# A change to a kernel

A Trainium2 kernel in raw Bass. Each change is traced through the code before it is run; then its result is given, and at the end why.

## The inputs

From the reference program:

~~~python
D_MODEL = 1024
BATCH = 1
SEQ = 256
DEPTH = 4
CHUNK = 64
Q_BLOCK = 128
HEAD_DIM = 64
FOX_HEADS = D_MODEL // HEAD_DIM
DIFF_HEADS = D_MODEL // (2 * HEAD_DIM)
ROT_DIM = HEAD_DIM // 4
ROPE_THETA = 500000.0
CONV_WIDTH = 31
D_FF = ((8 * D_MODEL // 3 + 127) // 128) * 128
N_MIXERS = 3
N_FOX = (DEPTH + 2) // 3
N_CONV = (DEPTH + 1) // 3
N_DIFF = DEPTH // 3
EPS = 1e-6
kernel_name = 'hybrid_fox_conformer_diffattn_trunk'
~~~

The reference program's inputs, by name, type and shape:

~~~text
x: float32 [1, 256, 1024]
positions: int32 [1, 256]
norm_ffn1: float32 [4, 1024]
norm_mix: float32 [4, 1024]
norm_ffn2: float32 [4, 1024]
ffn1_w_gate: float32 [4, 1024, 2816]
ffn1_w_up: float32 [4, 1024, 2816]
ffn1_w_down: float32 [4, 2816, 1024]
ffn2_w_gate: float32 [4, 1024, 2816]
ffn2_w_up: float32 [4, 1024, 2816]
ffn2_w_down: float32 [4, 2816, 1024]
fox_w_in: float32 [2, 1024, 3088]
fox_b_f: float32 [2, 16]
fox_q_gain: float32 [2, 64]
fox_k_gain: float32 [2, 64]
fox_w_out: float32 [2, 1024, 1024]
conv_w_pw1: float32 [1, 1024, 2048]
conv_b_pw1: float32 [1, 2048]
conv_w_dw: float32 [1, 31, 1024]
conv_b_dw: float32 [1, 1024]
conv_ln_g: float32 [1, 1024]
conv_ln_b: float32 [1, 1024]
conv_w_pw2: float32 [1, 1024, 1024]
conv_b_pw2: float32 [1, 1024]
diff_w_in: float32 [1, 1024, 3072]
diff_q_gain: float32 [1, 64]
diff_k_gain: float32 [1, 64]
diff_lambda_q1: float32 [1, 64]
diff_lambda_k1: float32 [1, 64]
diff_lambda_q2: float32 [1, 64]
diff_lambda_k2: float32 [1, 64]
diff_sub_gain: float32 [1, 128]
diff_w_out: float32 [1, 1024, 1024]
~~~

## The kernel

This version passes the check below. Parts that the changes do not touch are left out, as marked.

~~~python
import math
from contextlib import ExitStack
import concourse.bass as bass
from concourse import mybir
F32 = mybir.dt.float32
F32R = mybir.dt.float32r
I32 = mybir.dt.int32
BF16 = mybir.dt.bfloat16
ALU = mybir.AluOpType
ACT = mybir.ActivationFunctionType
AX = mybir.AxisListType
P = 128
DEPTH = 4
SEQ = 256
D = 1024
KT = D // P
D_FF = ((8 * D // 3 + 127) // 128) * 128
PAIRS = D_FF // 256
HEAD = 64
FOX_HEADS = D // HEAD
GROUPS = D // 256
TAPS = 31
# ... lines 23 to 32 stand in the diff
MASKED = -1e30
ROUND = 1.5 * 2.0 ** 23
TWO_PI_1, TWO_PI_2 = 6.28125, 1.9350051879882812e-3
TWO_PI_3 = 2.0 * math.pi - TWO_PI_1 - TWO_PI_2
MIXERS = ["fox", "conv", "diff"]
PHASES = [k for i in range(DEPTH) for k in ("ffn", MIXERS[i % 3], "ffn")]
BLOCKS = {"ffn": 2 * PAIRS + 4 * len(DOWN), "fox": 4 * GROUPS, "conv": 3 * GROUPS, "diff": 4 * GROUPS}
NORM_COL = 0
PW1_COL = NORM_COL + 3 * DEPTH * KT
DW_B_COL = PW1_COL + 16
LN_G_COL = DW_B_COL + KT
LN_B_COL = LN_G_COL + KT
# ... lines 45 to 51 stand in the diff
    n_blocks = starts[-1]
    def number(i):
        family = {"ffn": ("ffn",), "fox": ("fox", "diff"), "diff": ("fox", "diff"), "conv": ("conv",)}[phases[i]]
        return sum(k in family for k in phases[:i])
    def layer_of(i):
        return i // 3
    with ExitStack() as ctx:
        def sb(name, shape, dt=F32):
            return ctx.enter_context(nc.sbuf_tensor("sb_" + name, shape, dt))
        def sem(name):
            return ctx.enter_context(nc.semaphore(name))
        with ExitStack() as landing:
            raw = landing.enter_context(nc.sbuf_tensor("sb_raw", [P, RING, 2048], F32))
# ... lines 65 to 67 left out
        x_square = sb("x_square", [P, KT, SEQ])
# ... lines 69 to 72 left out
        root = sb("root", [P, SEQ + 2])
        inv_rms = sb("inv_rms", [P, SEQ + 2])
        gate_in = sb("gate_in", [P, 512])
        gate_silu = sb("gate_silu", [P, 512])
        gate_scaled = sb("gate_scaled", [P, 512])
        hidden = sb("hidden", [P, 512])
# ... lines 79 to 88 left out
        ones_bf = sb("ones_bf", [P, P], BF16)
        wide = sb("wide", [P, 4096])
        neg_cum_wide = wide[:, 0:FOX_HEADS * SEQ // 2].bitcast(BF16)
# ... lines 92 to 99 stand in the diff
        chunked = sb("chunked", [P, 384])
        swap = sb("swap", [P, P])
        vec = sb("vec", [P, VEC_COLS])
        vec_rows = wide[:, 2048:2560].rearrange("p (a n) -> p a n", a=4)
        head_rows = wide[0:7, 2560:2560 + P]
        eps = sb("eps", [P, 1])
# ... lines 106 to 109 left out
        pos_int = wide[:, 2688:2944].bitcast(I32)
        pos = wide[:, 2944:3200]
        angle, turns = wide[:, 3200:3456], wide[:, 3456:3712]
# ... lines 113 to 115 left out
        lam_rows = wide[:, 3712:3968].rearrange("p (a n) -> p a n", a=4)
        lam_products = wide[:, 3968:4096].rearrange("p (a n) -> p a n", a=2)
        lam_sums = sb("lam_sums", [P, 2])
        lam_exps = sb("lam_exps", [P, 2])
        lam_gap = sb("lam_gap", [P, 1])
        neg_lam = sb("neg_lam", [P, 1])
        with ExitStack() as during_ffn:
# ... lines 123 to 128 stand in the diff
        qT, kT = sb("qT", [P, 512]), sb("kT", [P, 512])
        v_nat = sb("v_nat", [P, 2, 256])
        scores = [sb(f"scores{i}", [P, 384]) for i in range(2)]
        probsT = [sb(f"probsT{i}", [P, 384]) for i in range(2)]
        neg_max = [sb(f"neg_max{i}", [P, 2]) for i in range(2)]
        inv_sum = [sb(f"inv_sum{i}", [P, 2]) for i in range(2)]
        o_copy, o_square, o_normal = hidden, gate_in, gate_silu
        o_inv = sb("o_inv", [P, 512])
# ... lines 137 to 144 stand in the diff
        names = (
            "x_loaded norm_loaded vec_loaded const_loaded pool_consts dve_consts out_stored "
            "block_done out_bank_done sumsq_done high_ready low_ready "
# ... lines 148 to 151 left out
            "q_sum_done k_sum_done q_normed k_normed q_swapped k_swapped q_cos q_sin k_cos k_sin "
            "q_ready k_ready v_ready v_half_ready scores_done score_added masked exp_ready exp_half "
            "inv_sum_ready probs_ready probs_half probs_turned probsT_ready pv_done o_high_ready o_bank_free "
# ... lines 155 to 166 stand in the diff
        def slot(t, b):
            return t[:, b % RING, :]
        def width(b):
# ... lines 170 to 175 left out
        def out_banks(T):
            return slice(2 * (T % 2), 2 * (T % 2) + 2)
# ... lines 178 to 181 left out
        def over_tokens(row, n=2):
            return row.unsqueeze(1).broadcast_to([P, n, SEQ])
        fox_scale = HEAD ** -0.5
# ... lines 185 to 194 stand in the diff
        block = ctx.enter_context(nc.Block())
        @block.sync
        def _(sp):
            def load(b, src):
                if b >= RING:
                    sp.wait_ge(S["block_done"], b - RING + 1)
                dst = slot(raw, b)[:, 0:width(b)].rearrange("p (k n) -> p k n", k=src.shape[1])
                sp.dma_start(dst, src).then_inc(raw_landed[b % RING], 16)
            def columns(w, at):
                return w[:, bass.ds(at, 256)].rearrange("(k p) n -> p k n", p=P)
            def rows(w, at):
                return w[bass.ds(at, 256), :].rearrange("(f p) n -> p f n", p=P)
            def small_loads():
                at = 0
                for name in ("conv_b_pw1", "conv_b_dw", "conv_ln_g", "conv_ln_b", "conv_b_pw2"):
# ... lines 210 to 219 stand in the diff
                        sp.dma_start(head_rows[r:r + n, HEAD * half:HEAD * half + HEAD], A[name]
                                      ).then_inc(S["vec_loaded"], 16)
                    r += n
                sp.dma_start(head_rows[6:7, :], A["diff_sub_gain"]).then_inc(S["vec_loaded"], 16)
                sp.dma_start(pos_int, A["positions"].broadcast_to([P, SEQ])).then_inc(S["const_loaded"], 16)
                sp.dma_start(fox_bias_rows[:, :], A["fox_b_f"]).then_inc(S["const_loaded"], 16)
# ... lines 226 to 231 stand in the diff
                b, n, layer = starts[i], number(i), layer_of(i)
                if kind == "ffn":
                    which = "ffn1" if i % 3 == 0 else "ffn2"
                    wg, wu, wd = (A[f"{which}_w_{m}"][layer] for m in ("gate", "up", "down"))
                    for p in range(PAIRS):
                        load(b + 2 * p, columns(wg, 256 * p))
                        load(b + 2 * p + 1, columns(wu, 256 * p))
                        if i == 0 and p == 0:
                            small_loads()
                    for T in range(4):
                        for c, (first, last) in enumerate(DOWN):
# ... lines 243 to 253 stand in the diff
                    if kind == "fox":
                        if n:
                            sp.wait_ge(S["gate_w_ready"], which)
                        sp.dma_start(gate_w[:, :, :],
                                     w_in[:, 3 * D:3 * D + FOX_HEADS].rearrange("(k p) n -> p k n", p=P)
                                     ).then_inc(S["gate_w_loaded"], 16)
                    for j in range(GROUPS):
                        for part in range(3):
                            load(b + 3 * j + part, columns(w_in, part * D + 256 * j))
                    for j in range(GROUPS):
                        load(b + 3 * GROUPS + j, rows(w_out, 256 * j))
            for T in range(4):
                for tt in range(2):
                    sp.wait_ge(S["token_tile_1_copied" if tt else "token_tile_0_copied"], T + 1)
                    cols = slice(T * 256, (T + 1) * 256)
                    sp.dma_start(out[0, tt * P:(tt + 1) * P, cols], by_token[tt][:, cols]
                                 ).then_inc(S["out_stored"], 16)
            sp.wait_ge(S["out_stored"], 128)
        @block.gpsimd
        def _(pool):
            zero = [ident, ones_heads, swap, causal, chunked]
            for t in zero:
# ... lines 276 to 284 stand in the diff
                                   channel_multiplier=1).then_inc(S["pool_consts"], 1)
                pool.wait_ge(S["pool_consts"], done + 1)
                pool.memset(chunked[0:HEAD, at + HEAD:at + P], MASKED).then_inc(S["pool_consts"], 1)
                pool.wait_ge(S["pool_consts"], done + 2)
                done += 2
            for m in range(2):
                r = slice(HEAD * m, HEAD * m + HEAD)
                pool.memset(ones_heads[r, r], 1.0).then_inc(S["pool_consts"], 1)
                pool.wait_ge(S["pool_consts"], done + 1 + m)
            def fold_squares(i):
                c, total, two = 7 * i, square_sum[:, :], square_pair[:, :]
                def add(dst, a, b):
                    pool.tensor_tensor(dst, a, b, ALU.add).then_inc(S["square_folded"], 1)
# ... lines 298 to 300 left out
                add(total, x_square[:, 0, :], x_square[:, 1, :])
                for T in (1, 2, 3):
                    pool.wait_ge(S["xsq_ready"], 4 * i + T + 1)
                    add(two, x_square[:, 2 * T, :], x_square[:, 2 * T + 1, :])
                    pool.wait_ge(S["square_folded"], c + 2 * T)
                    add(total, total, two)
                    if T < 3:
                        pool.wait_ge(S["square_folded"], c + 2 * T + 1)
            def spread_cums(w):
                pool.wait_ge(S["cum_parts_ready"], w + 1)
                shape = [P, 4, SEQ]
                for g in range(GROUPS):
                    heads = slice(4 * g, 4 * g + 4)
# ... lines 314 to 329 stand in the diff
                    spread_cums(i // 9)
# ... lines 331 to 341 stand in the diff
            for kind, name in enumerate(("norm_ffn1", "norm_mix", "norm_ffn2")):
                act.dma_start(vec_rows[32 * kind:32 * kind + 32, 0, :], rows_of(A[name])).then_inc(S["norm_loaded"], 16)
            def split_high(b):
                if b >= n_blocks:
                    return
                act.wait_ge(raw_landed[b % RING], 16 * (b // RING + 1))
                act.activation(slot(w_high, b)[:, 0:width(b)], slot(raw, b)[:, 0:width(b)], ACT.Copy
                               ).then_inc(S["high_ready"], 1)
            def high_and_square(i, T):
                col = NORM_COL + (i % 3) * DEPTH * KT + layer_of(i) * KT
# ... lines 352 to 357 left out
            def boundary(i):
# ... lines 359 to 367 left out
                width = SEQ + 2 if phases[i] in ("fox", "diff") else SEQ
# ... lines 369 to 371 left out
                act.activation(root[:, 0:width], bank[3 if phases[i] == "ffn" else 7][:, 0:width], ACT.Sqrt,
                               scale=1.0 / D, bias=eps[:, :]).then_inc(S["root_ready"], 1)
# ... lines 374 to 382 left out
            def ffn(i):
# ... lines 384 to 389 left out
                def silu(p):
                    act.wait_ge(S["gate_in_ready"], PAIRS * f + p + 1)
                    act.activation(gate_silu[:, :], gate_in[:, :], ACT.Silu).then_inc(S["silu_ready"], 1)
# ... lines 393 to 413 left out
            def attention(i):
                a, b, fox = number(i), starts[i], phases[i] == "fox"
                w = i // 9
                def inverse(x, g, u):
# ... lines 418 to 424 left out
                    act.activation(buf[:, :], buf[:, :], ACT.Exp, scale=-0.5).then_inc(S[x + "_inv_ready"], 1)
# ... lines 426 to 536 left out
                else:
# ... lines 538 to 550 left out
                    split_high(e + 4)
# ... lines 552 to 554 left out
                    split_high(e + 5)
            def conv(i):
                b = starts[i]
                for j in range(GROUPS):
                    split_high(b + 2 * j + 2)
                    split_high(b + 2 * j + 3)
                    act.wait_ge(S["conv_g_ready"], j + 1)
                    for m in range(2):
# ... lines 563 to 579 stand in the diff
                    act.wait_ge(S["ln_scaled"], T + 1)
                    for t in (2 * T, 2 * T + 1):
                        act.activation(ln_work[:, t, :], y_conv[:, t, :], ACT.Silu,
                                       scale=vec[:, LN_G_COL + t:LN_G_COL + t + 1],
                                       bias=vec[:, LN_B_COL + t:LN_B_COL + t + 1]).then_inc(S["ln_silu"], 1)
# ... lines 585 to 592 stand in the diff
                boundary(i)
                {"ffn": ffn, "fox": attention, "diff": attention, "conv": conv}[kind](i)
            for T in range(4):
                act.wait_ge(S["final_turned"], 2 * T + 2)
# ... lines 597 to 599 left out
        def _(dve):
            def split_low(b):
                if b >= n_blocks:
                    return
                dve.wait_ge(S["high_ready"], b + 1)
                dve.tensor_tensor(slot(w_low, b)[:, 0:width(b)], slot(raw, b)[:, 0:width(b)],
                                  slot(w_high, b)[:, 0:width(b)].bitcast(F32), ALU.subtract
                                  ).then_inc(S["low_ready"], 1)
# ... lines 608 to 614 left out
            def update_x(i, T):
# ... lines 616 to 627 left out
                elif phases[i - 1] == "ffn":
                    sums = banks[:, out_banks(T), :]
                    dve.scalar_tensor_tensor(xT[:, 2 * T:2 * T + 2, :], sums[:, :, SEQ:], 0.5,
                                             xT[:, 2 * T:2 * T + 2, :], ALU.mult, ALU.add).then_inc(S["x_half"], 1)
                    dve.wait_ge(S["x_half"], 4 * sum(k == "ffn" for k in phases[:i - 1]) + T + 1)
                    dve.scalar_tensor_tensor(xT[:, 2 * T:2 * T + 2, :], sums[:, :, 0:SEQ], 0.5,
                                             xT[:, 2 * T:2 * T + 2, :], ALU.mult, ALU.add).then_inc(S["x_ready"], 1)
                else:
                    dve.tensor_tensor(xT[:, 2 * T:2 * T + 2, :], pair(bank[T][:, :]), xT[:, 2 * T:2 * T + 2, :],
                                      ALU.add).then_inc(S["x_ready"], 1)
            def x_lows(i, T):
                col = NORM_COL + (i % 3) * DEPTH * KT + layer_of(i) * KT
# ... lines 640 to 644 left out
            def boundary(i):
                col = NORM_COL + (i % 3) * DEPTH * KT + layer_of(i) * KT
# ... lines 647 to 666 left out
                width = SEQ + 2 if phases[i] in ("fox", "diff") else SEQ
                dve.wait_ge(S["root_ready"], i + 1)
                dve.reciprocal(inv_rms[:, 0:width], root[:, 0:width]).then_inc(S["inv_rms_ready"], 1)
                dve.wait_ge(S["inv_rms_ready"], i + 1)
            def before_tables():
# ... lines 672 to 675 left out
                dve.tensor_reduce(lam_sums[:, :], lam_products, AX.X, ALU.add).then_inc(S["lam_step"], 1)
                dve.wait_ge(S["vec_turned"], 1)
                dve.tensor_copy(rope_cols[:, :], bank[6][:, ROPE_AT:ROPE_AT + 3]).then_inc(S["rope_step"], 1)
                dve.tensor_copy(pos, pos_int).then_inc(S["rope_step"], 1)
                dve.wait_ge(S["rope_step"], 2)
                dve.tensor_scalar(angle[:, :], pos, rope_cols[:, 0:1], None, ALU.mult).then_inc(S["rope_step"], 1)
                dve.wait_ge(S["rope_step"], 3)
                dve.tensor_scalar(turns[:, :], angle[:, :], 1.0 / (2.0 * math.pi), ROUND, ALU.mult, ALU.add
# ... lines 684 to 686 left out
                for n, part in enumerate((TWO_PI_1, TWO_PI_2, TWO_PI_3)):
                    dve.wait_ge(S["rope_step"], 5 + n)
                    dve.scalar_tensor_tensor(angle[:, :], turns[:, :], -part, angle[:, :], ALU.mult, ALU.add
                                             ).then_inc(S["rope_step"], 1)
                dve.wait_ge(S["rope_step"], 8)
# ... lines 692 to 698 stand in the diff
                for col, n, scale in ((HEAD_COL, 2, fox_scale), (HEAD_COL + 4, 1, fox_scale),
                                      (HEAD_COL + 6, 1, 1.0 - lambda_init)):
                    dve.tensor_scalar(vec[:, col:col + n], vec[:, col:col + n], scale, None, ALU.mult
                                      ).then_inc(S["vec_copied"], 1)
                dve.tensor_copy(fox_bias[:, :], bank[6][0:FOX_HEADS, BIAS_AT:BIAS_AT + 2]).then_inc(S["rope_step"], 1)
            def after_tables():
# ... lines 705 to 708 left out
                dve.tensor_scalar(neg_lam[:, :], lam_gap[:, :], -lambda_init, None, ALU.add).then_inc(S["lam_step"], 1)
                dve.tensor_scalar(not_rotated[:, :], rope_cols[:, 2:3], -1.0, 1.0, ALU.mult, ALU.add
                                  ).then_inc(S["rope_step"], 1)
                dve.wait_ge(S["act_rope_step"], 3)
                dve.tensor_scalar(sinT[:, :], sinT[:, :], rope_cols[:, 1:2], None, ALU.mult).then_inc(S["rope_step"], 1)
# ... lines 714 to 719 left out
            def ffn(i):
                b, f = starts[i], number(i)
                def gate(p):
# ... lines 723 to 725 left out
                    dve.tensor_tensor(gate_part[:, :, :], banks[:, at:at + 2, 0:SEQ], gate_part[:, :, :],
                                      ALU.add).then_inc(S["gate_sum_ready"], 1)
                    dve.wait_ge(S["gate_sum_ready"], c)
                    dve.tensor_tensor(pair(gate_in[:, :]), gate_part[:, :, :], over_tokens(inv_rms[:, 0:SEQ]),
                                      ALU.mult).then_inc(S["gate_in_ready"], 1)
                def scaled(p):
                    dve.wait_ge(S["silu_ready"], PAIRS * f + p + 1)
                    dve.tensor_tensor(pair(gate_scaled[:, :]), pair(gate_silu[:, :]), over_tokens(inv_rms[:, 0:SEQ]),
                                      ALU.mult).then_inc(S["gate_scaled_ready"], 1)
                def up(p):
# ... lines 736 to 738 left out
                    dve.tensor_tensor(up_part[:, :, :], banks[:, at:at + 2, 0:SEQ], up_part[:, :, :],
                                      ALU.add).then_inc(S["up_sum_ready"], 1)
# ... lines 741 to 775 left out
            def attention(i):
# ... lines 777 to 787 left out
                def normed(x, j, u):
# ... lines 789 to 792 left out
                    dve.scalar_tensor_tensor(dst[:, :], raw_[:, :], vec[:, gain[x]:gain[x] + 1], inv[:, :],
                                             ALU.mult, ALU.mult).then_inc(S[x + ready], 1)
# ... lines 795 to 805 left out
                def rotary_sum(x, j, u):
# ... lines 807 to 809 left out
                    dve.tensor_tensor(fin[:, :], x_cos[:, :], x_sin[:, :], ALU.add).then_inc(S[x + "_ready"], 1)
                def mask_and_max(m, g, u):
# ... lines 812 to 815 left out
                    for qb, cols in parts:
                        if fox:
                            cq = neg_cum_q[:, bass.ds(u * 4 + (FOX_HEADS * qb + 4 * g + m), 1)]
                            dve.scalar_tensor_tensor(s[:, cols], src[:, cols], cq, causal[:, cols],
                                                     ALU.subtract, ALU.add).then_inc(S["score_added"], 1)
# ... lines 821 to 837 left out
                def combine(h, g, u):
# ... lines 839 to 843 left out
                    for qb, cols in enumerate((slice(0, P), slice(P, 384))):
                        dve.tensor_scalar(scores[0][:, cols], scores[0][:, cols], inv_sum[0][:, qb:qb + 1], None,
                                          ALU.mult).then_inc(S["probs_half"], 1)
# ... lines 847 to 862 left out
                def o_normalised(g, u):
                    dve.wait_ge(S["o_inv_ready"], g + u + 1)
                    dve.scalar_tensor_tensor(o_normal[:, :], o_copy[:, :], vec[:, HEAD_COL + 6:HEAD_COL + 7],
                                             o_inv[:, :], ALU.mult, ALU.mult).then_inc(S["o_normed"], 1)
# ... lines 867 to 884 left out
                def split_cum():
# ... lines 886 to 888 left out
                    if w:
                        dve.wait_ge(S["neg_cum_ready"], GROUPS * w)
                    for c in range(3):
                        rows = slice(32 * c, 32 * c + FOX_HEADS)
                        dve.tensor_copy(cum_part[:, :], neg_cumT[:, :]).then_inc(S["cum_split_step"], 1)
                        dve.wait_ge(S["cum_split_step"], 7 * w + 3 * c + 1)
                        ins = dve.tensor_copy(cum_parts[rows, :], cum_part[:, :])
                        if c < 2:
                            ins.then_inc(S["cum_split_step"], 1)
                            dve.tensor_tensor(neg_cumT[:, :], neg_cumT[:, :], cum_part[:, :], ALU.subtract
                                              ).then_inc(S["cum_split_step"], 1)
                            dve.wait_ge(S["cum_split_step"], 7 * w + 3 * c + 3)
                        else:
                            ins.then_inc(S["cum_parts_ready"], 1)
# ... lines 903 to 987 left out
                else:
# ... lines 989 to 995 left out
                    split_low(e + 2)
# ... lines 997 to 999 left out
                    split_low(e + 3)
                    split_low(e + 4)
                    o_normalised(g, 0)
                    o_part(g, 0)
# ... lines 1004 to 1034 stand in the diff
                                      over_tokens(inv_rms[:, 0:SEQ]), ALU.mult).then_inc(S["conv_g_ready"], 1)
                    dve.wait_ge(S["conv_a_ready"], j + 1)
# ... lines 1037 to 1064 stand in the diff
                dve.reciprocal(ln_inv[:, :], root[:, 0:SEQ]).then_inc(S["ln_inv_ready"], 1)
                dve.wait_ge(S["ln_inv_ready"], 1)
                for T in range(4):
                    dve.tensor_tensor(y_conv[:, 2 * T:2 * T + 2, :], y_conv[:, 2 * T:2 * T + 2, :],
                                      over_tokens(ln_inv[:, :]), ALU.mult).then_inc(S["ln_scaled"], 1)
                for T in range(4):
                    dve.wait_ge(S["o_high_ready"], o_before[i] + T + 1)
# ... lines 1072 to 1079 stand in the diff
            dve.wait_ge(S["dve_consts"], 3)
            half = ROT // 2
            per_head = rope_rows[:, :, :].rearrange("o r (h a c) -> o r h a c", h=2, c=half)
            for c in range(half):
                dve.memset(per_head[:, 0, :, 0:2, c], ROPE_THETA ** (-2.0 * c / ROT)).then_inc(S["dve_consts"], 1)
            dve.memset(per_head[:, 1, :, 0, :], -1.0).then_inc(S["dve_consts"], 1)
            dve.memset(per_head[:, 1, :, 1, :], 1.0).then_inc(S["dve_consts"], 1)
            dve.memset(per_head[:, 2, :, 0:2, :], 1.0).then_inc(S["dve_consts"], 1)
            dve.memset(row_sum[0][:, :], 1.0).then_inc(S["o_bank_free"], 1)
            dve.memset(cum_parts[:, :], 0.0).then_inc(S["dve_consts"], 1)
            dve.memset(ones_bf[:, :], 1.0).then_inc(S["dve_consts"], 1)
            dve.memset(head_of_row[:, :], 0.0).then_inc(S["dve_consts"], 1)
            dve.wait_ge(S["pool_consts"], N_POOL_CONSTS)
            for h in range(2):
                for c in range(2):
                    dve.tensor_copy(swap[:, HEAD * h + half * c:HEAD * h + half * (c + 1)],
                                    ident[:, HEAD * h + half * (1 - c):HEAD * h + half * (2 - c)]
                                    ).then_inc(S["dve_consts"], 1)
            dve.wait_ge(S["dve_consts"], 21)
            for c in range(3):
# ... lines 1100 to 1105 stand in the diff
            dve.wait_ge(S["norm_copied"], 1)
            for i, kind in enumerate(phases):
                boundary(i)
# ... lines 1109 to 1113 left out
        def _(pe):
            def three_passes(dst, s_high, s_low, m_high, m_low, first, last, loose=False):
                pe.matmul(dst, s_high, m_high, start=first, stop=False, skip_group_check=loose)
                pe.matmul(dst, s_high, m_low, start=False, stop=False, skip_group_check=loose)
# ... lines 1118 to 1183 left out
            def final_turn(T):
# ... lines 1185 to 1190 left out
                for tt in range(2):
                    for n in range(2):
                        ins = pe.transpose(bank[4 + 2 * (T % 2) + tt][:, n * P:(n + 1) * P],
# ... lines 1194 to 1204 stand in the diff
                pe.transpose(bank[6][0:FOX_HEADS, BIAS_AT:BIAS_AT + 2], fox_bias_rows[:, :], ident[0:2, 0:2])
                for r in range(3):
                    ins = pe.matmul(bank[6][:, ROPE_AT + r:ROPE_AT + r + 1], rope_rows[:, r, :], ones[0:1, 0:1],
# ... lines 1208 to 1263 left out
            def attention(i):
# ... lines 1265 to 1267 left out
                def score_pair(r, g, u):
                    c = 16 * a + 4 * g + 2 * r + 4 * u
                    if r == 0:
                        pe.wait_ge(S["q_ready"], 4 * a + g + u + 1)
                        pe.wait_ge(S["k_ready"], 4 * a + g + u + 1)
                        if fox:
                            pe.wait_ge(S["neg_cum_ready"], GROUPS * w + g + u + 1)
# ... lines 1275 to 1279 left out
                    for qb, cols, keys in parts:
                        for m in range(2):
                            rows = slice(HEAD * m, HEAD * m + HEAD)
# ... lines 1283 to 1287 left out
                    if fox:
                        for m in range(2):
                            at = u * (4 * SEQ) + (4 * g + 2 * r + m) * SEQ
                            for qb, cols, keys in parts:
                                ins = pe.matmul(bank[4 + m][:, cols], ones_bf[:, :],
                                                neg_cum_wide[:, bass.ds(at, keys)], start=False, stop=True,
                                                skip_group_check=True)
# ... lines 1295 to 1433 left out
                if fox:
# ... lines 1435 to 1438 left out
                    pe.wait_ge(S["v_ready"], 4 * a + GROUPS)
# ... lines 1440 to 1453 left out
                else:
# ... lines 1455 to 1458 left out
                    pe.wait_ge(S["v_ready"], 4 * a + GROUPS)
# ... lines 1460 to 1472 left out
            def conv(i):
                b = starts[i]
                for j in range(2 * GROUPS):
                    if j == 0:
                        first_block(i, bank[0])
                        continue
                    wait_block(b + j)
                    if j >= 4:
# ... lines 1481 to 1509 stand in the diff
                    rows_block(b + 2 * GROUPS + n, o_high[:, 2 * n:2 * n + 2, :], o_low[:, 2 * n:2 * n + 2, :],
                               n == 0, n == GROUPS - 1)
            pe.wait_ge(S["pool_consts"], N_POOL_CONSTS)
            pe.wait_ge(S["dve_consts"], DVE_CONSTS)
            pe.wait_ge(S["norm_loaded"], 16 * 3)
            pe.transpose(bank[6][:, NORM_AT:NORM_AT + 96], vec_rows[0:96, 0, :], ident[0:96, 0:96]
# ... lines 1516 to 1548 left out
~~~

## The check

Each version is built for the chip and then run in the instruction-level simulator with its race detector on. The run must end, and the outputs must be finite and agree with the reference within bounds. A version can fail by a data race, a semaphore race, a deadlock, NaN or inf, wrong values, a read of memory that it has not written, or a refusal by the build. The simulator fills memory that was never written with NaN and refuses most reads of bytes that still belong to an earlier tile.

## Change 1, to the kernel above

~~~diff
--- before.py
+++ after.py
@@ -23,10 +23,10 @@
 ROT = HEAD // 4
 ROPE_THETA = 500000.0
 EPS = 1e-6
-PE_BANK = {4: 7, 5: 4, 6: 5, 7: 6}
-SHARED, SHARED_TAPS = 4, 26
-TAP_CHUNKS = [(t, k0, n) for t in PE_BANK
-              for k0, n in ((0, 16), (16, (SHARED_TAPS if t == SHARED else TAPS) - 16))]
+SHIFTS, LANE = 4, P // 4
+ROUNDS = -(-TAPS // SHIFTS)
+WINDOW = SEQ + SHIFTS * (ROUNDS - 1)
+PADDED = WINDOW + SHIFTS - 1
 RING = 5
 FF_TILES = D_FF // P
 DOWN = [(0, 8), (8, 16), (16, FF_TILES)]
@@ -45,7 +45,7 @@
 PW2_COL = LN_B_COL + KT
 HEAD_COL = PW2_COL + KT
 DW_COL = HEAD_COL + 7
-VEC_COLS = DW_COL + TAPS * KT
+VEC_COLS = DW_COL + ROUNDS * KT * SHIFTS
 def build_trunk(nc, A, out):
     phases = PHASES
     starts = [sum(BLOCKS[k] for k in phases[:i]) for i in range(len(phases) + 1)]
@@ -92,8 +92,10 @@
         neg_cum_heads = neg_cum_wide.rearrange("p (h n) -> p h n", h=FOX_HEADS)
         by_token = [wide[:, tt * D:(tt + 1) * D] for tt in range(2)]
         row_sum = [sb(f"row_sum{i}", [P, 2]) for i in range(2)]
-        y_conv = x_square
+        y_conv, y_sum = x_square, hidden[:, 0:SEQ]
+        tap_weights = wide.rearrange("p (s r g c) -> p s r g c", s=4, r=ROUNDS, g=P // LANE)
         ident = sb("ident", [P, P])
+        lane_of_row = sb("lane_of_row", [P, LANE])
         ones = sb("ones", [P, P])
         ones_heads = sb("ones_heads", [P, P])
         causal = sb("causal", [P, 384])
@@ -123,6 +125,8 @@
             h_both = during_ffn.enter_context(nc.sbuf_tensor("sb_h_both", [P, 2, FF_TILES, SEQ], F32R))
             gate_part = during_ffn.enter_context(nc.sbuf_tensor("sb_gate_part", [P, 2, SEQ], F32))
             up_part = during_ffn.enter_context(nc.sbuf_tensor("sb_up_part", [P, 2, SEQ], F32))
+        with ExitStack() as during_taps:
+            u_shifted = during_taps.enter_context(nc.sbuf_tensor("sb_u_shifted", [P, KT, P // LANE, WINDOW], F32))
         q_raw, k_raw = sb("q_raw", [P, 512]), gate_scaled
         q_square, k_square = sb("q_square", [P, 512]), sb("k_square", [P, 512])
         q_inv, k_inv = sb("q_inv", [P, 512]), sb("k_inv", [P, 512])
@@ -137,8 +141,9 @@
         lam_inv_sum = sb("lam_inv_sum", [P, 2])
         o_high = sb("o_high", [P, KT, SEQ], F32R)
         o_low = sb("o_low", [P, KT, SEQ], F32R)
-        u_pad = sb("u_pad", [P, KT, TAPS - 1 + SEQ])
-        ln_work = u_pad[:, :, TAPS - 1:]
+        u_pad = sb("u_pad", [P, KT, PADDED])
+        u = u_pad[:, :, TAPS - 1:TAPS - 1 + SEQ]
+        ln_work = u
         ln_inv = q_raw[:, 0:SEQ]
         banks = ctx.enter_context(nc.psum_tensor("banks", [P, 8, 512], F32))
         bank = [banks[:, i, :] for i in range(8)]
@@ -155,12 +160,13 @@
             "o_copied o_sq_ready o_sum_done o_log_ready o_inv_ready o_normed lam_scaled "
             "gate_w_loaded gate_w_ready logits_done logit_ready logit_parts logit_min_ready "
             "cum_turned cum_q_ready neg_cumT_ready neg_cum_ready "
-            "conv_a_ready conv_g_ready sigmoid_ready u_ready pads_ready tap_done mean_done centred centred_sq var_done "
+            "conv_a_ready conv_g_ready sigmoid_ready u_ready pads_ready y_sum_step mean_done centred centred_sq var_done "
             "ln_root_ready ln_inv_ready ln_scaled ln_silu "
             "final_turned token_tile_0_copied token_tile_1_copied square_folded "
-            "diagonals_ready diagonals_used tile_convolved cum_split_step cum_parts_ready"
+            "tap_weights_ready taps_done tile_convolved cum_split_step cum_parts_ready"
         ).split()
         S = {n: sem(n) for n in names}
+        shifted_landed = [sem(f"shifted_landed{t}") for t in range(KT)]
         raw_landed = [sem(f"raw_landed{i}") for i in range(RING)]
         def rows_of(v):
             return v.rearrange("a (t p) -> (a t) p", p=P)
@@ -185,10 +191,10 @@
         lambda_init = 0.8 - 0.6 * math.exp(-0.3 * 2)
         def norm_bank(x, j, fox):
             return bank[4 if x == "k" and j == 0 and not fox else 3]
-        ROPE_AT, BIAS_AT, NORM_AT = 304, 308, 320
-        N_POOL_CONSTS = 13
-        DVE_CONSTS = 24
-        DVE_TAPS = TAPS * SHARED + TAPS - SHARED_TAPS
+        ROPE_AT, BIAS_AT, NORM_AT = 312, 316, 320
+        N_POOL_CONSTS = 14
+        DVE_CONSTS = 28
+        N_VEC_LOADS = 5 + TAPS + 9
         turned_before = [sum({"fox": FOX_HEADS, "diff": FOX_HEADS // 2}.get(k, 0) for k in phases[:i])
                          for i in range(len(phases))]
         o_before = [GROUPS * sum(k != "ffn" for k in phases[:i]) for i in range(len(phases))]
@@ -210,10 +216,12 @@
                     n = 16 if name == "conv_b_pw1" else 8
                     sp.dma_start(vec_rows[at:at + n, 1, :], rows_of(A[name])).then_inc(S["vec_loaded"], 16)
                     at += n
-                taps = rows_of(A["conv_w_dw"][0])
-                for half in range(2):
-                    sp.dma_start(vec_rows[0:124, 2 + half, :], taps[124 * half:124 * half + 124, :]
-                                  ).then_inc(S["vec_loaded"], 16)
+                for k in range(TAPS):
+                    r, shift = k // SHIFTS, k % SHIFTS
+                    rows = slice(32 * (r % 4), 32 * (r % 4) + 32)
+                    sp.dma_start(vec_rows[rows, 2 + r // 4, LANE * shift:LANE * shift + LANE],
+                                 A["conv_w_dw"][0][k:k + 1, :].rearrange("a (t c) -> (a t) c", c=LANE)
+                                 ).then_inc(S["vec_loaded"], 16)
                 r = 0
                 for name, n in (("fox_q_gain", 2), ("fox_k_gain", 2), ("diff_q_gain", 1), ("diff_k_gain", 1)):
                     for half in range(2):
@@ -226,6 +234,14 @@
                 for m, name in enumerate(("q1", "k1", "q2", "k2")):
                     sp.dma_start(lam_rows[:, m, :], A["diff_lambda_" + name].broadcast_to([P, HEAD])
                                   ).then_inc(S["const_loaded"], 16)
+            def shift_copies(t):
+                sp.wait_ge(S["u_ready"], t + 1)
+                for shift in range(SHIFTS):
+                    rows = slice(LANE * shift, LANE * shift + LANE)
+                    for g in range(P // LANE):
+                        sp.dma_start(u_shifted[rows, t, g, :],
+                                     u_pad[LANE * g:LANE * g + LANE, t, shift:shift + WINDOW]
+                                     ).then_inc(shifted_landed[t], 16)
             for tt in range(2):
                 sp.dma_start(by_token[tt], A["x"][0, tt * P:(tt + 1) * P, :]).then_inc(S["x_loaded"], 16)
             for i, kind in enumerate(phases):
@@ -243,11 +259,19 @@
                             load(b + 2 * PAIRS + len(DOWN) * T + c,
                                  wd[first * P:last * P, 256 * T:256 * T + 256].rearrange("(k p) n -> p k n", p=P))
                 elif kind == "conv":
-                    for j in range(GROUPS):
-                        load(b + 2 * j, columns(A["conv_w_pw1"][0], 256 * j))
-                        load(b + 2 * j + 1, columns(A["conv_w_pw1"][0], D + 256 * j))
-                    for j in range(GROUPS):
-                        load(b + 2 * GROUPS + j, rows(A["conv_w_pw2"][0], 256 * j))
+                    def block_source(n):
+                        if n < 2 * GROUPS:
+                            return columns(A["conv_w_pw1"][0], n % 2 * D + 256 * (n // 2))
+                        return rows(A["conv_w_pw2"][0], 256 * (n - 2 * GROUPS))
+                    for n in range(3 * GROUPS):
+                        load(b + n, block_source(n))
+                        if n >= 6 and n % 2 == 0:
+                            if n == 6:
+                                sp.wait_ge(S["pads_ready"], 2)
+                            shift_copies(n - 6)
+                            shift_copies(n - 5)
+                    shift_copies(KT - 2)
+                    shift_copies(KT - 1)
                 else:
                     which = layer // 3
                     w_in, w_out = A[kind + "_w_in"][which], A[kind + "_w_out"][which]
@@ -276,9 +300,11 @@
                 pool.memset(t[:, :], 0.0).then_inc(S["pool_consts"], 1)
             pool.memset(ones[:, :], 1.0).then_inc(S["pool_consts"], 1)
             pool.wait_ge(S["pool_consts"], 6)
+            pool.memset(vec_rows[P - LANE:P, 3, P - LANE:P], 0.0).then_inc(S["pool_consts"], 1)
+            pool.wait_ge(S["pool_consts"], 7)
             pool.affine_select(out=ident[:, :], in_=ident[:, :], compare_op=ALU.not_equal, fill=1.0, base=0,
                                pattern=[[-1, P]], channel_multiplier=1).then_inc(S["pool_consts"], 1)
-            done = 7
+            done = 8
             for at in (0, 256):
                 pool.affine_select(out=causal[:, at:at + P], in_=causal[:, at:at + P], compare_op=ALU.is_ge,
                                    fill=MASKED, base=0, pattern=[[-1, P]],
@@ -314,16 +340,15 @@
                     pool.tensor_tensor(neg_cum_heads[:, heads, :], cum_parts[:, :].unsqueeze(1).broadcast_to(shape),
                                        head_of_row[:, heads].unsqueeze(2).broadcast_to(shape),
                                        ALU.mult).then_inc(S["neg_cum_ready"], 1)
-            def diagonals(chunks):
-                for n in chunks:
-                    t, k0, taps = TAP_CHUNKS[n]
-                    if n > 1:
-                        pool.wait_ge(S["diagonals_used"], n - 1)
-                    col, at, shape = DW_COL + k0 * KT + t, n % 2 * 2048, [P, taps, P]
-                    pool.tensor_tensor(wide[:, at:at + taps * P].rearrange("p (k c) -> p k c", c=P),
-                                       ident[:, :].unsqueeze(1).broadcast_to(shape),
-                                       vec[:, col:col + (taps - 1) * KT + 1:KT].unsqueeze(2).broadcast_to(shape),
-                                       ALU.mult).then_inc(S["diagonals_ready"], 1)
+            def build_tap_weights(t):
+                if t >= 4:
+                    pool.wait_ge(S["taps_done"], t - 3)
+                shape = [P, ROUNDS, P // LANE, LANE]
+                taps = vec[:, DW_COL:VEC_COLS].rearrange("p (r t g) -> p r t g", r=ROUNDS, t=KT)[:, :, t, :]
+                pool.tensor_tensor(tap_weights[:, t % 4, :, :, :],
+                                   lane_of_row[:, :].unsqueeze(1).unsqueeze(1).broadcast_to(shape),
+                                   taps.unsqueeze(3).broadcast_to(shape), ALU.mult
+                                   ).then_inc(S["tap_weights_ready"], 1)
             for i, kind in enumerate(phases):
                 fold_squares(i)
                 if kind == "fox":
@@ -331,11 +356,14 @@
                 elif kind == "conv":
                     pool.wait_ge(S["block_done"], starts[i])
                     pool.memset(u_pad[:, :, 0:TAPS - 1], 0.0).then_inc(S["pads_ready"], 1)
-                    diagonals(range(2, len(TAP_CHUNKS)))
+                    pool.memset(u_pad[:, :, TAPS - 1 + SEQ:], 0.0).then_inc(S["pads_ready"], 1)
+                    for t in range(4, KT):
+                        build_tap_weights(t)
                 if i + 1 < len(phases) and phases[i + 1] == "conv":
                     pool.wait_ge(S["vec_copied"], 7)
                     pool.wait_ge(S["block_done"], starts[i])
-                    diagonals(range(2))
+                    for t in range(4):
+                        build_tap_weights(t)
         @block.scalar
         def _(act):
             act.preload_act_table_set("sqrt_and_others")
@@ -563,17 +591,18 @@
                         col = PW1_COL + KT + 2 * j + m
                         act.activation(gate_silu[:, m * SEQ:(m + 1) * SEQ], gate_scaled[:, m * SEQ:(m + 1) * SEQ],
                                        ACT.Sigmoid, bias=vec[:, col:col + 1]).then_inc(S["sigmoid_ready"], 1)
-                split_high(b + 2 * GROUPS + 2)
-                for n, (t, at) in enumerate(PE_BANK.items()):
-                    act.wait_ge(S["diagonals_used"], 2 * n + 2)
-                    act.activation(y_conv[:, t, :], bank[at][:, 0:SEQ], ACT.Identity,
+                for t in range(KT):
+                    if t < 3:
+                        split_high(b + 2 * GROUPS + 2 + t)
+                    act.wait_ge(S["taps_done"], t + 1)
+                    act.activation(y_conv[:, t, :], bank[4 + t % 4][:, 0:SEQ], ACT.Identity,
                                    bias=vec[:, DW_B_COL + t:DW_B_COL + t + 1]).then_inc(S["tile_convolved"], 1)
                 for T in range(4):
                     act.wait_ge(S["centred"], T + 1)
                     act.activation(ln_work[:, 2 * T:2 * T + 2, :], y_conv[:, 2 * T:2 * T + 2, :], ACT.Square
                                    ).then_inc(S["centred_sq"], 1)
                 act.wait_ge(S["var_done"], 1)
-                act.activation(root[:, 0:SEQ], bank[5][:, 0:SEQ], ACT.Sqrt, scale=1.0 / D, bias=eps[:, :]
+                act.activation(root[:, 0:SEQ], bank[0][:, SEQ:], ACT.Sqrt, scale=1.0 / D, bias=eps[:, :]
                                ).then_inc(S["ln_root_ready"], 1)
                 e = b + 2 * GROUPS
                 for T in range(4):
@@ -585,8 +614,7 @@
                     act.wait_ge(S["ln_silu"], 2 * T + 2)
                     act.activation(o_high[:, 2 * T:2 * T + 2, :], ln_work[:, 2 * T:2 * T + 2, :], ACT.Copy
                                    ).then_inc(S["o_high_ready"], 1)
-                for k in range(3, 6):
-                    split_high(e + k)
+                split_high(e + 5)
             act.wait_ge(S["pool_consts"], N_POOL_CONSTS)
             act.wait_ge(S["dve_consts"], DVE_CONSTS)
             for i, kind in enumerate(phases):
@@ -692,7 +720,7 @@
                 dve.tensor_scalar(angle[:, :], angle[:, :], math.pi, -math.pi, ALU.min, ALU.max
                                   ).then_inc(S["rope_step"], 1)
                 at = 0
-                for col, width in ((PW1_COL, 48), (DW_COL, 124), (DW_COL + 124, 124), (HEAD_COL, 7)):
+                for col, width in ((PW1_COL, 48), (DW_COL, P), (DW_COL + P, P), (HEAD_COL, 7)):
                     dve.tensor_copy(vec[:, col:col + width], bank[6][:, at:at + width]).then_inc(S["vec_copied"], 1)
                     at += width
                 dve.wait_ge(S["vec_copied"], 4)
@@ -1004,31 +1032,11 @@
                     split_low(e + 5)
             def conv(i):
                 b = starts[i]
-                count = [0]
-                def first_taps(tiles):
-                    for t in tiles:
-                        dve.tensor_scalar(y_conv[:, t, :], u_pad[:, t, 0:SEQ], vec[:, DW_COL + t:DW_COL + t + 1],
-                                          vec[:, DW_B_COL + t:DW_B_COL + t + 1], ALU.mult, ALU.add
-                                          ).then_inc(S["tap_done"], 1)
-                        count[0] += 1
-                def more_taps(tiles, k0, rounds, a_round):
-                    n = len(tiles)
-                    with dve.Fori(0, rounds) as r:
-                        for k in range(a_round):
-                            for m, t in enumerate(tiles):
-                                dve.wait_ge(S["tap_done"], count[0] + n * (k - 1) + m + 1 + r * (n * a_round))
-                                dve.scalar_tensor_tensor(
-                                    y_conv[:, t, :], u_pad[:, t, bass.ds(r * a_round + (k0 + k), SEQ)],
-                                    vec[:, bass.ds(r * (a_round * KT) + (DW_COL + (k0 + k) * KT + t), 1)],
-                                    y_conv[:, t, :], ALU.mult, ALU.add).then_inc(S["tap_done"], 1)
-                    count[0] += n * rounds * a_round
                 for j in range(GROUPS):
                     split_low(b + 2 * j + 2)
                     dve.wait_ge(S["block_done"], b + 2 * j + 1)
                     dve.tensor_tensor(pair(gate_in[:, :]), pair(bank[2 * (j % 2)][:, :]),
                                       over_tokens(inv_rms[:, 0:SEQ]), ALU.mult).then_inc(S["conv_a_ready"], 1)
-                    if j:
-                        more_taps((0, 1), 6 * j - 2, 1, 3)
                     split_low(b + 2 * j + 3)
                     dve.wait_ge(S["block_done"], b + 2 * j + 2)
                     dve.tensor_tensor(pair(gate_scaled[:, :]), pair(bank[2 * (j % 2) + 1][:, :]),
@@ -1037,28 +1045,23 @@
                     dve.wait_ge(S["sigmoid_ready"], 2 * j + 2)
                     for m in range(2):
                         t = 2 * j + m
-                        dve.scalar_tensor_tensor(u_pad[:, t, TAPS - 1:], gate_in[:, m * SEQ:(m + 1) * SEQ],
+                        dve.scalar_tensor_tensor(u[:, t, :], gate_in[:, m * SEQ:(m + 1) * SEQ],
                                                  vec[:, PW1_COL + t:PW1_COL + t + 1],
                                                  gate_silu[:, m * SEQ:(m + 1) * SEQ], ALU.add, ALU.mult
                                                  ).then_inc(S["u_ready"], 1)
                     dve.wait_ge(S["u_ready"], 2 * j + 2)
-                    if j == 0:
-                        dve.wait_ge(S["pads_ready"], 1)
-                        first_taps((0, 1))
-                    if j < GROUPS - 1:
-                        more_taps((0, 1), 6 * j + 1, 1, 3)
                 e = b + 2 * GROUPS
-                more_taps((0, 1), 19, 4, 3)
-                first_taps((2, 3))
-                more_taps((2, 3), 1, 5, 5)
-                split_low(e + 2)
-                dve.wait_ge(S["tile_convolved"], 1)
-                dve.wait_ge(S["tap_done"], count[0])
-                more_taps((2, 3, SHARED), SHARED_TAPS, 1, 5)
-                assert count[0] == DVE_TAPS
+                for k in range(2, 5):
+                    split_low(e + k)
+                for t in range(1, KT - 1):
+                    dve.wait_ge(S["tile_convolved"], t + 1)
+                    if t > 1:
+                        dve.wait_ge(S["y_sum_step"], t - 1)
+                    dve.tensor_tensor(y_sum, y_sum if t > 1 else y_conv[:, 0, :], y_conv[:, t, :], ALU.add
+                                      ).then_inc(S["y_sum_step"], 1)
                 dve.wait_ge(S["mean_done"], 1)
                 for T in range(4):
-                    dve.scalar_tensor_tensor(y_conv[:, 2 * T:2 * T + 2, :], over_tokens(bank[7][:, 0:SEQ]), -1.0 / D,
+                    dve.scalar_tensor_tensor(y_conv[:, 2 * T:2 * T + 2, :], over_tokens(bank[0][:, 0:SEQ]), -1.0 / D,
                                              y_conv[:, 2 * T:2 * T + 2, :], ALU.mult, ALU.add
                                              ).then_inc(S["centred"], 1)
                 dve.wait_ge(S["ln_root_ready"], 1)
@@ -1072,8 +1075,7 @@
                     dve.tensor_tensor(o_low[:, 2 * T:2 * T + 2, :], ln_work[:, 2 * T:2 * T + 2, :],
                                       o_high[:, 2 * T:2 * T + 2, :].bitcast(F32), ALU.subtract
                                       ).then_inc(S["o_bank_free"], 1)
-                for k in range(3, 6):
-                    split_low(e + k)
+                split_low(e + 5)
             dve.memset(eps[:, :], EPS).then_inc(S["dve_consts"], 1)
             dve.memset(half_pi[:, :], math.pi / 2).then_inc(S["dve_consts"], 1)
             dve.memset(rope_rows[:, :, :], 0.0).then_inc(S["dve_consts"], 1)
@@ -1100,6 +1102,9 @@
                 rows = slice(32 * c, 32 * c + 32)
                 dve.tensor_copy(head_of_row[rows, :], ident[rows, 32 * c:32 * c + FOX_HEADS]
                                 ).then_inc(S["dve_consts"], 1)
+            for c in range(P // LANE):
+                rows = slice(LANE * c, LANE * c + LANE)
+                dve.tensor_copy(lane_of_row[rows, :], ident[rows, rows]).then_inc(S["dve_consts"], 1)
             dve.wait_ge(S["norm_turned"], 1)
             dve.tensor_copy(vec[:, NORM_COL:NORM_COL + 96], bank[6][:, NORM_AT:NORM_AT + 96]
                             ).then_inc(S["norm_copied"], 1)
@@ -1194,11 +1199,11 @@
                                            xT[:, 2 * T + n, tt * P:(tt + 1) * P], ident[:, :])
                     ins.then_inc(S["final_turned"], 1)
             def turn_vectors():
-                pe.wait_ge(S["vec_loaded"], 16 * 16)
+                pe.wait_ge(S["vec_loaded"], 16 * N_VEC_LOADS)
                 pe.wait_ge(S["const_loaded"], 96)
                 pe.wait_ge(S["norm_copied"], 1)
                 at = 0
-                for n, rows in enumerate((48, 124, 124)):
+                for n, rows in enumerate((48, P, P)):
                     pe.transpose(bank[6][:, at:at + rows], vec_rows[0:rows, n + 1, :], ident[0:rows, 0:rows])
                     at += rows
                 pe.transpose(bank[6][:, at:at + 7], head_rows[:, :], ident[0:7, 0:7])
@@ -1481,29 +1486,26 @@
                         pe.wait_ge(S["conv_g_ready" if j % 2 else "conv_a_ready"], j // 2 - 1)
                     columns_half(bank[j % 4], b + j, 0)
                     columns_half(bank[j % 4], b + j, 1).then_inc(S["block_done"], 1)
-                pe.wait_ge(S["pads_ready"], 1)
-                for n, (t, k0, taps) in enumerate(TAP_CHUNKS):
-                    last_tap = (SHARED_TAPS if t == SHARED else TAPS) - 1
-                    pe.wait_ge(S["u_ready"], t + 1)
-                    pe.wait_ge(S["diagonals_ready"], n + 1)
-                    for k in range(taps):
-                        at = n % 2 * 2048 + k * P
-                        ins = pe.matmul(bank[PE_BANK[t]][:, 0:SEQ], wide[:, at:at + P],
-                                        u_pad[:, t, k0 + k:k0 + k + SEQ],
-                                        start=k0 + k == 0, stop=k0 + k == last_tap)
-                    ins.then_inc(S["diagonals_used"], 1)
-                for k, t in enumerate((5, 6, 0, 1, 2, 3, SHARED, 7)):
-                    if t > SHARED:
-                        pe.wait_ge(S["tile_convolved"], t - SHARED + 1)
-                    elif t < 2:
-                        pe.wait_ge(S["tap_done"], 2 * TAPS)
-                    else:
-                        pe.wait_ge(S["tap_done"], DVE_TAPS - SHARED + t)
-                    ins = pe.matmul(bank[7][:, 0:SEQ], ones[:, :], y_conv[:, t, :], start=k == 0, stop=k == KT - 1)
-                ins.then_inc(S["mean_done"], 1)
+                for t in range(KT):
+                    pe.wait_ge(shifted_landed[t], 16 * SHIFTS * (P // LANE))
+                    pe.wait_ge(S["tap_weights_ready"], t + 1)
+                    if t >= 4:
+                        pe.wait_ge(S["tile_convolved"], t - 3)
+                    for r in range(ROUNDS):
+                        for g in range(P // LANE):
+                            ins = pe.matmul(bank[4 + t % 4][LANE * g:LANE * g + LANE, 0:SEQ], tap_weights[:, t % 4, r, g, :],
+                                            u_shifted[:, t, g, SHIFTS * r:SHIFTS * r + SEQ],
+                                            start=r == 0, stop=r == ROUNDS - 1, skip_group_check=True)
+                    ins.then_inc(S["taps_done"], 1)
+                pe.wait_ge(S["y_sum_step"], KT - 2)
+                pe.matmul(bank[0][:, 0:SEQ], ones[:, :], y_sum, start=True, stop=False, skip_group_check=True)
+                pe.wait_ge(S["tile_convolved"], KT)
+                pe.matmul(bank[0][:, 0:SEQ], ones[:, :], y_conv[:, KT - 1, :], start=False, stop=True,
+                          skip_group_check=True).then_inc(S["mean_done"], 1)
                 for k in range(KT):
                     pe.wait_ge(S["centred_sq"], k // 2 + 1)
-                    ins = pe.matmul(bank[5][:, 0:SEQ], ones[:, :], ln_work[:, k, :], start=k == 0, stop=k == KT - 1)
+                    ins = pe.matmul(bank[0][:, SEQ:], ones[:, :], ln_work[:, k, :], start=k == 0, stop=k == KT - 1,
+                                    skip_group_check=True)
                 ins.then_inc(S["var_done"], 1)
                 for n in range(GROUPS):
                     pe.wait_ge(S["o_bank_free"], o_before[i] + n + 2)
~~~

### Trace

1. Hunks in order.
- Constants: `SHIFTS`=4, `LANE`=32, `ROUNDS`=8, `WINDOW`=284, `PADDED`=287; `VEC_COLS` = `DW_COL`+256.
- `y_sum` aliases `hidden[:, 0:256]`; `tap_weights` views `wide` as [4, 8, 4, 32]; new `lane_of_row`.
- `u_shifted` [128, 8, 4, 284] in a closed scope; `u_pad` width 287; `u`, `ln_work` = columns 30:286.
- Semaphores renamed; eight `shifted_landed`.
- `ROPE_AT`=312, `BIAS_AT`=316, pool count 14, DVE count 28, `N_VEC_LOADS`=45.
- SP: 31 tap DMAs into `vec_rows`; `shift_copies`; conv loads interleaved with it.
- Pool: memset of `vec_rows[96:128, 3, 96:128]`; `build_tap_weights`; second pad memset.
- ACT: evacuates banks 4 to 7; Sqrt from `bank[0][:, SEQ:]`; `split_high` moved.
- DVE: wider copies from bank 6; taps removed; `y_sum` adds; centring from bank 0; `lane_of_row` copies.
- PE: transposes 48/128/128; tap matmuls; mean and variance in bank 0.

2. Space. `u_shifted` takes 8·4·284·4 = 36352 bytes per partition. `h_both` takes 2·22·256·4 = 45056, plus 4096 for the two parts. The scope of `u_shifted` closes before `q_raw` is allocated, so it adds nothing to the peak set by later tensors. Other growth is under 200 bytes.

3. What does `u_shifted` overlay? Its scope opens after `during_ffn` closed and closes before the attention tensors are made, so they may start at the same address. In order: `q_raw`, `q_square`, `k_square`, `q_inv`, `k_inv`, `qT`, `kT`, `v_nat` at 2048 each = 16384; scores and probsT 6144, to 22528; small tensors 32; `o_inv` to 24608; `lam_inv_sum`; `o_high` 8192 to about 32800; `o_low` to about 41000; then `u_pad`. `u_shifted` ends at 36352, inside `o_low`, below `u_pad`. Diff context lines 126 to 136 appear complete, so source and destination of the shift DMAs do not overlap. `ln_inv` (`q_raw`), `o_high`, `o_low` are written after `ln_root_ready`, which follows `var_done`, `mean_done` and all tap matmuls. An earlier user, `h_both`, finishes before `u_ready`, which descends from the conv boundary. Ordered on both sides.

4. Counts. Pool: 5 zero memsets + `ones` = 6, new memset 7, `ident` 8, `done = 8`, two rounds of 2 give 12, `ones_heads` 14. Matches `N_POOL_CONSTS`. DVE: 24 + 4 copies = 28; the copies follow `wait_ge(pool_consts)`. `vec_loaded`: 5 + 31 + 4·2 + 1 = 45. Bank 6: 48+128+128 = 304, head columns 304:311, rope 312:315, bias 316:318, norm 320. No overlap.

5. The new Pool memset. `vec_rows = wide[:, 2048:2560]`, so plane 3, columns 96:128 is `wide[96:128, 2528:2560]`. Tap k=28,29,30 (r=7) writes rows 96:128, plane 3, columns 0:96; tap 31 does not exist, so the memset fills the gap without touching DMA bytes. `by_token` covers `wide[:, 0:2048]`. PE waits `pool_consts` ≥ 14 before any transpose. All of planes 2 and 3 is written once.

6. Tap arithmetic. After the transpose `vec[32s+c, DW_COL + 32r + 4t + g]` = w[4r+s, 128t+32g+c], since the row index `(a t)` with c=32 runs over 32 channel groups, 4t+g. The view "(r t g)" matches. `tap_weights[32s+c, r, g, c']` = δ(c,c')·w. `u_shifted[32s+c, t, g, n]` = `u_pad[32g+c, t, s+n]`. The matmul gives out[32g+c', n] = Σ_s w[4r+s]·u_pad[.., s+4r+n], the old sum over k. Last read: s=3, 3+284 = 287 = `PADDED`; column 286 is zeroed by the second pad memset and meets a zero weight. Each g writes its own quadrant with `start` at r=0; the Trainium skill, "PSUM — Partial Sum Buffer", says groups in different quadrants of one bank are independent. Output start partitions 0/32/64/96 are column tiles the TensorE rules allow.

7. `wide` reuse. Slots 0 to 3 now fill all 4096 columns in the FFN before conv, as the two old chunks did (0:2048, 2048:4096), behind the same waits `vec_copied` 7 and `block_done`. Slot t%4 is rewritten after `taps_done` ≥ t−3. `lane_of_row` is read by Pool long after DVE wrote it, ordered through `xsq_ready` from ACT, which waited for 28.

8. SP order: can it block? With e = b+8: load b+6 needs `block_done` ≥ b+2; then `u_ready` 1, 2 need j=0 on DVE: `split_low(b+2)`, `(b+3)`, already loaded. `pads_ready` 2 needs `block_done` ≥ b and precedes the `taps_done` waits on Pool. Load b+8 needs b+4 done; `u_ready` 4 needs blocks b+4, b+5. Load b+10 (e+2) needs b+6 done; `u_ready` 6 needs b+6, b+7, issued. Load b+11 needs b+7 done; `u_ready` 8 needs `split_low(b+8)`, `(b+9)`, issued. Then SP enters the next FFN: load e+4 needs `block_done` ≥ e+4−5+1 = e, met once the eight column blocks end. Load e+5 needs e+1, that is the first `rows_block`.

9. ACT and DVE splits. ACT: t=0 `split_high(e+2)`, t=1 e+3, t=2 e+4, all landed without taps. `split_high(e+5)` stands after the `o_high` copies, which the first `rows_block` needs. DVE: `split_low(e+4)` waits `high_ready` ≥ e+5, given by ACT at t=2 after `taps_done` 2, which needs only `u_ready`. No cycle. Slot safety: e+4 reuses the slot of b+7, done before the load.

10. Tap banks. ACT reads bank 4+t%4 after `taps_done` t+1; PE rewrites after `tile_convolved` t−3. Bank 7 holds the boundary sum, read at `root_ready`, before `u_ready`. The write to `y_conv` (`x_square`) follows Pool's fold, which the boundary sum needed; that PE wait is left out.

11. `y_sum`. t=1 adds tiles 0 and 1 after `tile_convolved` 2; t=6 waits step 5; six increments; PE waits 6, then adds tile 7 after `tile_convolved` 8. Centring overwrites `y_conv` after `mean_done`. `hidden` was last used in the prior FFN.

12. Bank 0 entry. Column block j=4 wrote bank 0; DVE read it at its j=2 before `u_ready` 5, chained through `conv_a_ready` waits and `shifted_landed`. The mean matmul comes later.

13. Bank 0 shared by mean and variance. Does PE write it while DVE reads it? DVE issues four centring ops, T=0..3, each reading `bank[0][:, 0:SEQ]` and incrementing `centred`. ACT squares pair T after `centred` ≥ T+1. PE, k=0: `pe.wait_ge(S["centred_sq"], k // 2 + 1)` = 1, then writes `bank[0][:, SEQ:]` on all 128 partitions. That wait implies only `centred` ≥ 1. DVE reads at T=1,2,3 are unordered against matmuls k=0,1; T=2,3 against k=2,3; T=3 against k=4,5. The old code put the mean in bank 7 and the variance in bank 5. The same PSUM page states that a TensorE write and a VectorE read on one bank and quadrant collide even at disjoint columns. No line orders them; `skip_group_check` concerns accumulation groups only.

14. After that: the variance `start` clears bits, not data, so the mean survives. `rows_block` into bank 0 waits `o_bank_free`, after ACT's Sqrt read.

15. Weighing. Counts, layout, space and liveness close. The one fault is step 13, a missing order present on every schedule, met in the conv phase with nothing earlier failing. The timing may let DVE finish first, but the accesses remain unordered, so a bank conflict report is expected. A build refusal of the column-tiled fp32 matmul is a lesser possibility.

Verdict before the run: it fails with a data race (chance of passing: 24 in 100).

### Result

The version failed with a data race.

~~~text
PsumBankConflict: PSUM bank conflict (core 0): PE WRITE(banks) and the earlier DVE READ(banks) both use PSUM bank 0, partitions 0-31, and nothing orders them: the earlier instruction is DVE instruction #639 and engine PE is only synchronized with DVE instructions through #636.
Prior Instruction I-4557 : DVE TensorScalarPtr out=[dt.float32@sb_x_square_set+1536:[[2048, 128], [1, 512]]] in=[dt.float32@banks_set:[[4096, 128], [0, 2], [1, 256]], -0.0009765625, dt.float32@sb_x_square_set+1536:[[2048, 128], [1, 512]]] op0=AluOpType.mult reverse0=False op1=AluOpType.add reverse1=False apply_transpose=False is_tensor_scalar_addr=False is_scalar_tensor_tensor=True is_tensor_tensor_scan=False negate_second_output=False  update:S[centred]++1
Current Instruction I-11676 :  PE Matmult wait:S[centred_sq]>=1 out=[dt.float32@banks_set+256:[[4096, 128], [1, 256]]] in=[dt.float32@sb_u_pad_set+30:[[2296, 128], [1, 256]], dt.float32@sb_ones_set:[[128, 128], [1, 128]]] start_tensor_calc=True stop_tensor_calc=False tile_size=(128, 128) tile_position=(0, 0) 
~~~

## Trying a fix

Step 13 of the trace found this. DVE #639 is the `centred` instruction for T=3, reading `banks` columns 0 to 255; PE I-11676 is the k=0 variance matmul at `banks_set+256`, whose `S[centred_sq]>=1` orders it only through #636, T=0.

~~~diff
--- before.py
+++ after.py
@@ -1503,4 +1503,5 @@
                 pe.matmul(bank[0][:, 0:SEQ], ones[:, :], y_conv[:, KT - 1, :], start=False, stop=True,
                           skip_group_check=True).then_inc(S["mean_done"], 1)
+                pe.wait_ge(S["centred"], 4)
                 for k in range(KT):
                     pe.wait_ge(S["centred_sq"], k // 2 + 1)
~~~

The count 4 on `centred` is reached only after all four centring reads of bank 0, so every variance matmul now follows them. DVE needs only `mean_done` to issue these four, so no cycle arises. The mean is no longer needed when `start` clears the written-bits. The remaining risk is a later fault that this one hid, around `split_high(e + 5)`, the values of the tap sums or the reuse of bank 0; the trace checked these, so passing is likely. Chance of passing: 85 in 100.

The patched version passed the check.

The run confirms that `pe.wait_ge(S["centred"], 4)` cures the fault in this check; the patched version was not run on a chip. While the variance stays in bank 0, the wait adds no needless order. It gives up the overlap of the first variance matmuls with the later centring operations. Another place, not run: variance and Sqrt read in `bank[5][:, 0:SEQ]`, whose last ACT read precedes `tile_convolved` 8.

## Why change 1 failed

The rule that decides the case comes from the Trainium skill, "PSUM — Partial Sum Buffer", and the message agrees with it: two engines on one bank and quadrant collide even at disjoint columns. The kernel before the change had the same `centred_sq` waits, but its mean was in bank 7 and its variance in bank 5. A chip is exposed too: if the accesses overlap in time (not run), that page reports a collision error and wrong read data.

The trace in hindsight. Step 13 decided it, with the right pair of accesses. Step 7 is false in one point, without harm: it says that the two old chunks filled `wide` as 0:2048 and 2048:4096. The second held only 10 taps of tile `SHARED`, so it ended at column 3328, and columns 3328:4096 are newly overwritten in that FFN. The waits are as step 7 says, and the patched version keeps these writes. Step 9's "needs only `u_ready`" is too narrow, without harm: before `taps_done` 2 PE also waits for `shifted_landed` and `tap_weights_ready`. The shift copies need `u_ready` and `pads_ready`, and Pool builds the first four tiles' weights in the FFN before, so neither waits for `split_low(e+4)`.

Step 3 rested on an assumed allocation order, ignoring padding; steps 7 and 10 rested on left-out waits. The build accepted the column-tiled fp32 matmuls, which settles step 15's doubt. The patched version keeps the `u_shifted` overlay and the tap layout, so the simulator accepts both. The trace named no second fault, and the run of the patched version showed none.

To carry over. When a change packs two results into one PSUM bank, list every DVE or ACT access, read or write, to the quadrants that PE also writes, at whatever columns, and check that each is ordered against each of PE's writes there. Where the accesses come first, the wait before PE's write must cover the last of them, not only the first.
